# A change to a kernel

A Trainium2 kernel in Tile for eight cores. Each change is traced through the code before it is run; then its result is given, and at the end why.

## The inputs

From the reference program:

~~~python
D_MODEL = 1024
BATCH = 1
SEQ = 1024
DEPTH = 1
D_MIX = D_MODEL
D_FOX = D_MIX // 2
D_RET = D_MIX - D_FOX
FOX_HEADS = 8
FOX_HEAD_DIM = D_FOX // FOX_HEADS
RET_HEADS = 4
RET_HEAD_DIM = D_RET // RET_HEADS
D_FF = 2816
BLOCK_Q = 128
RET_CHUNK = 128
ROPE_BASE = 10000.0
LN_EPS = 1e-5
N_MOD = 9
DEEPNORM_ALPHA = (2.0 * DEPTH) ** 0.25
DEEPNORM_BETA = (8.0 * DEPTH) ** -0.25
FFN_RES_WEIGHT = 0.5
SPLITS = [D_FOX, 2 * D_FOX, 3 * D_FOX, 3 * D_FOX + FOX_HEADS,
          3 * D_FOX + FOX_HEADS + D_RET, 3 * D_FOX + FOX_HEADS + 2 * D_RET,
          3 * D_FOX + FOX_HEADS + 3 * D_RET]
D_IN_PROJ = 3 * D_FOX + FOX_HEADS + 4 * D_RET
kernel_name = "fox_retnet_hymba_macaron_deepnorm_adaln"
_first_inputs = setup_float32
_narrow_inputs = setup_float32
~~~

The reference program's inputs, by name, type and shape, before any split over the cores:

~~~text
x: bfloat16 [1, 1024, 1024]
c: bfloat16 [1, 1024]
w_ada: bfloat16 [1, 1024, 9216]
b_ada: bfloat16 [1, 9216]
ffn1_w_gate: bfloat16 [1, 1024, 2816]
ffn1_w_up: bfloat16 [1, 1024, 2816]
ffn1_w_down: bfloat16 [1, 2816, 1024]
ln1_g: bfloat16 [1, 1024]
ln1_b: bfloat16 [1, 1024]
w_in: bfloat16 [1, 1024, 3592]
fox_b_f: bfloat16 [1, 8]
ret_gn_g: bfloat16 [1, 512]
ret_gn_b: bfloat16 [1, 512]
w_o: bfloat16 [1, 1024, 1024]
ln2_g: bfloat16 [1, 1024]
ln2_b: bfloat16 [1, 1024]
ffn2_w_gate: bfloat16 [1, 1024, 2816]
ffn2_w_up: bfloat16 [1, 1024, 2816]
ffn2_w_down: bfloat16 [1, 2816, 1024]
ln3_g: bfloat16 [1, 1024]
ln3_b: bfloat16 [1, 1024]
~~~

## The kernel

This version passes the check below. Parts that the changes do not touch are left out, as marked.

~~~python
from contextlib import ExitStack
import numpy as np
import ml_dtypes
from concourse import bass, mybir
from concourse.libnrt import (
    PhysicalAddress,
    get_dma_mask_from_physical,
    logical_to_physical_core_id,
)
BF = mybir.dt.bfloat16
F32 = mybir.dt.float32
ALU = mybir.AluOpType
ACTF = mybir.ActivationFunctionType
AX = mybir.AxisListType
POOL = mybir.EngineType.Pool
D = 1024
P = 128
KT = 8
FF = 1408
MT = 11
HD = 64
EPS = 1e-5
ALPHA = 2.0 ** 0.25
NEG = -1e30
FCH = [(0, 256), (256, 384), (640, 384), (1024, 384)]
PE, ACT, DVE, SP = (
# ... lines 27 to 31 left out
PKW = 652
TABW = 288
# ... lines 34 to 47 left out
def const_table():
    i = np.arange(P)
    ident = np.eye(P)
    trineg = np.where(i[None, :] <= i[:, None], 0.0, NEG)
    tri = (i[:, None] <= i[None, :]).astype(np.float64)
    sel = (i[:, None] % 32 == np.arange(4)[None, :]).astype(np.float64)
    t = np.concatenate([ident, tri, trineg, sel], axis=1)
    return t.astype(ml_dtypes.bfloat16)
# ... lines 56 to 77 left out
def phys_of_rank(arm, rank):
    base = arm.logical - arm.logical % 8
    return logical_to_physical_core_id(base + rank, arm.node_id_4, trn_type="TRN2")
def take(mask, taken, n):
    free = [e for e in range(16) if (mask >> e) & 1 and not (taken >> e) & 1]
    assert len(free) >= n, (mask, taken, n)
    return sum(1 << e for e in free[:n])
def fan_out(cc, me, dests, per):
    pinned = {}
    taken = 0
    order = sorted(dests, key=lambda d: bin(get_dma_mask_from_physical(me, d[0])).count("1"))
    for d in order:
        m = take(get_dma_mask_from_physical(me, d[0]), taken, per)
        taken |= m
        pinned[d[0]] = m
    return pinned
# ... lines 94 to 125 left out
def kernel(tc, ins, outs):
# ... lines 127 to 133 left out
    def after(later, earlier):
        tc.add_manual_dep(
            later.ins,
            earlier.ins.name,
            mybir.DependencyInfo(mybir.DependencyClass.Sync, mybir.DependencyReason.DATA),
            reason="paced load",
        )
    with ExitStack() as es:
        sb = es.enter_context(tc.sbuf_pool(name="sb", bufs=1))
        wp = es.enter_context(tc.sbuf_pool(name="wp", bufs=1))
        rp = es.enter_context(tc.sbuf_pool(name="rp", bufs=1))
        wk = es.enter_context(tc.sbuf_pool(name="wk", bufs=1))
        ps = es.enter_context(tc.psum_pool(name="ps", bufs=1))
        def mm(dt=F32, shape=None):
            return ps.tile(shape or [P, 512], dt, name="mmt", tag="mm", bufs=4)
        rm = [rp.tile([P, 8, n], F32, name=f"rm{n}") for n in (16, 24, 32)]
        rpr = [[rp.tile([P, D], BF, name=f"rpr{s}{b}") for b in range(2)] for s in range(2)]
        rpr.append(rpr[0])
        rpk = [rp.tile([P, 4, PKW], BF, name=f"rpk{b}") for b in range(2)]
        rst = [rp.tile([P, 4, 256], BF, name=f"rst{b}") for b in range(2)]
        finall = rp.tile([P, 8, D], BF, name="finall")
        adab = finall[:].rearrange("p a b -> p (a b)")
# ... lines 156 to 161 left out
        def sem():
            return sems.pop(0)
        paced = []
        def wload(out_, in_, lag=2, first=None):
            i = nc.sync.dma_start(out=out_, in_=in_)
            if first is not None:
                after(i, first)
            elif len(paced) >= lag:
                after(i, paced[-lag])
            paced.append(i)
            return i
        cin = sb.tile([P, 1], BF, name="cin")
        nc.sync.dma_start(out=cin[:], in_=ins["c"][0, :].unsqueeze(1))
        ada = sb.tile([P, 2048], BF, name="ada", tag="ff")
        nc.sync.dma_start(out=ada[:], in_=ins["w_ada"][0, :, 0:2048])
        cst = sb.tile([P, 388], BF, name="cst")
# ... lines 178 to 181 left out
        vrow = sb.tile([104, P], BF, name="vrow")
        nc.scalar.dma_start(out=vrow[0:72, :], in_=ins["b_ada"][0, :].rearrange("(a b) -> a b", b=P))
        xr = [sb.tile([P, D], BF, name=f"xr{b}", tag=f"xa{b}") for b in range(2)]
# ... lines 185 to 187 left out
        cact = sb.tile([P, 1], BF, name="cact")
# ... lines 189 to 193 left out
        tab = sb.tile([P, TABW], F32, name="tab")
        nc.scalar.dma_start(out=tab[:], in_=tab_d[bass.ds(pid, 1), :, :].squeeze(0))
        def gu_tile(i):
            return wp.tile([P, 2, KT, FCH[i][1]], BF, name=f"gu{i}", tag=f"gu{i}")
        def load_gu(tag, t, i, first=None, parts=(0, 1)):
            c0, cs = FCH[i]
            for j in parts:
                n = ("gate", "up")[j]
                src = ins[f"{tag}_w_{n}"][0, :, c0 : c0 + cs].rearrange("(k p) c -> p k c", p=P)
                wload(t[:, j, :, :], src, first=first if j == parts[0] else None)
        def lk(gu, j, k, m):
            c = m * P
            for (c0, cs), w in zip(FCH, gu):
                if c0 <= c < c0 + cs:
                    return w[:, j, k, c - c0 : c - c0 + P]
        def load_dn(tag):
            dw = []
            for n in range(2):
                d = wp.tile([P, MT, 512], BF, name=f"dw{n}", tag=f"dw{n}")
                src = ins[f"{tag}_w_down"][0, :, n * 512 : n * 512 + 512].rearrange("(m p) c -> p m c", p=P)
                for m0, m1 in ((0, 6), (6, 11)):
                    wload(d[:, m0:m1, :], src[:, m0:m1, :])
                dw.append(d)
            return dw
        brow = {}
        def load_brow(q):
            for n in ("g", "b"):
                t = sb.tile([P, D], BF, name=f"br{q}{n}", tag=f"br{q % 2}{n}")
                wload(t[:], ins[f"ln{q}_{n}"][0, :].partition_broadcast(P))
                brow[q, n] = t
        gu1 = [gu_tile(i) for i in range(4)]
        load_gu("ffn1", gu1[0], 0, parts=(0,))
        mod = sb.tile([P, 72], F32, name="mod")
        vcol = sb.tile([P, 104], F32, name="vcol")
        c0s = (0, 16, 40, 72)
        def ada_mm(q, src):
            n = c0s[q + 1] - c0s[q]
            p = mm()
            for j in range(n):
                nc.tensor.matmul(p[:, j : j + 1], src[:, j * P : (j + 1) * P], cact[:], start=True, stop=True)
            t = sb.tile([P, n], F32, name=f"adap{q}")
            cp = nc.vector.tensor_copy(t[:], p[:, 0:n])
            s = sem()
            group_send(tc, cc, t[:], s, lambda r: list(range(8)), lambda r: rm[q][:, r, :], 2)
            cc.wait_inc(s, 16, acquire=[rm[q][:]])
            return cp
        def ada_sum(q):
            c0, c1 = c0s[q], c0s[q + 1]
            nc.vector.tensor_reduce(mod[:, c0:c1], rm[q][:].rearrange("p r f -> p f r"), axis=AX.X, op=ALU.add)
            nc.vector.tensor_tensor(mod[:, c0:c1], mod[:, c0:c1], vcol[:, c0:c1], ALU.add)
        gb = {}
        AB = {}
        modb = sb.tile([P, 72], BF, name="modb")
        def gate_rows(q, c0, scale):
            t = sb.tile([P, D], BF, name=f"gb{q}")
            nc.vector.tensor_copy(modb[:, c0 : c0 + 8], mod[:, c0 : c0 + 8])
            for n in range(2):
                p = mm()
                for k in range(4):
                    col = c0 + n * 4 + k
                    nc.tensor.matmul(
                        p[:, k * P : (k + 1) * P],
                        modb[:, col : col + 1].to_broadcast([P, P]),
                        ident,
                        start=True,
                        stop=True,
                    )
                nc.scalar.mul(t[:, n * 512 : (n + 1) * 512], p[:], scale)
            gb[q] = t
        def ln_cols(q, sh, sc, lg):
            a = sb.tile([P, 8], F32, name=f"lnA{q}")
            b = sb.tile([P, 8], F32, name=f"lnB{q}")
            s_ = sb.tile([P, 8], F32, name=f"lnS{q}")
            nc.vector.tensor_scalar(s_[:], mod[:, sc : sc + 8], 1.0, None, ALU.add)
            nc.vector.tensor_tensor(a[:], s_[:], vcol[:, lg : lg + 8], ALU.mult)
            nc.vector.tensor_tensor(b[:], s_[:], vcol[:, lg + 8 : lg + 16], ALU.mult)
            nc.vector.tensor_tensor(b[:], b[:], mod[:, sh : sh + 8], ALU.add)
            AB[q] = (a, b)
# ... lines 272 to 276 left out
        W1 = load_dn("ffn1")
# ... lines 278 to 280 left out
        xT = sb.tile([P, KT, 256], BF, name="xT", tag="hx")
# ... lines 282 to 290 left out
        sc1 = sb.tile([P, 8], F32, name="sc1")
        nc.vector.tensor_scalar(sc1[:], mod[:, 8:16], 1.0, None, ALU.add)
        hT1 = sb.tile([P, KT, 256], BF, name="hT1", tag="hh")
        for k in range(KT):
            if k % 4 != 3:
                nc.vector.tensor_scalar(
                    hT1[:, k, :], xT[:, k, :], sc1[:, k : k + 1], mod[:, k : k + 1], ALU.mult, ALU.add
                )
            else:
                nc.scalar.activation(
                    hT1[:, k, :], xT[:, k, :], ACTF.Identity, bias=mod[:, k : k + 1], scale=sc1[:, k : k + 1]
                )
        diag = sb.tile([P, 10, P], BF, name="diag")
        m01 = sb.tile([P, 10], BF, name="m01")
        nc.gpsimd.memset(adab[:, 7168:8192], 0.0)
        nc.gpsimd.tensor_copy(m01[:], tab[:, 268:278])
        for c in range(10):
            nc.gpsimd.tensor_scalar(diag[:, c, :], ident, tab[:, 268 + c : 269 + c], None, ALU.mult)
        lfx = []
        for b in range(2):
            t = sb.tile([P, 2, 4, 32], BF, name=f"lfx{b}")
            nc.gpsimd.memset(t[:], 0.0)
            lfx.append(t)
            nc.gpsimd.tensor_scalar(xr[b][:], xr[b][:], ALPHA, None, ALU.mult)
        ff1 = sb.tile([P, MT, 256], BF, name="ff1", tag="ff")
        for m in range(MT):
            if m == 9:
                ada_mm(1, adab[:, 0:3072])
            p = mm()
            for j in range(2):
                for k in range(KT):
                    nc.tensor.matmul(
                        p[:, j * 256 : j * 256 + 256], lk(gu1, j, k, m), hT1[:, k, :], start=k == 0, stop=k == KT - 1
                    )
            t = wk.tile([P, 256], BF, name="sil", bufs=3)
            nc.scalar.activation(t[:], p[:, 0:256], ACTF.Silu)
            nc.vector.tensor_tensor(ff1[:, m, :], t[:], p[:, 256:512], ALU.mult)
        wi = ins["w_in"][0, :, :].rearrange("(k p) c -> p k c", p=P)
        win = []
        for i, (parts, n) in enumerate(
            (
# ... lines 332 to 336 left out
        ):
            t = wp.tile([P, KT, n], BF, name=f"win{i}", tag=f"gu{i}")
# ... lines 339 to 344 left out
        gnb = sb.tile([P, 2, 256], BF, name="gnb")
        nc.sync.dma_start(out=gnb[:, 0, :], in_=ins["ret_gn_g"][0, :].partition_broadcast(P))
        nc.sync.dma_start(out=gnb[:, 1, :], in_=ins["ret_gn_b"][0, :].partition_broadcast(P))
        bfc = sb.tile([P, 4], BF, name="bfc")
        nc.sync.dma_start(out=bfc[:], in_=ins["fox_b_f"][0, bass.ds(hp * 4, 4)].partition_broadcast(P))
        wo = wp.tile([P, 4, D], BF, name="wo")
# ... lines 351 to 356 left out
        def rsqrt_half(v, n):
            y = wk.tile([P, n], F32, name=f"rsq{n}", bufs=2)
            t = wk.tile([P, n], F32, name=f"rst{n}", bufs=2)
# ... lines 360 to 371 left out
        class Red:
            def __init__(self, stage, b, resid):
                self.stage, self.b, self.resid = stage, b, resid
                self.s = wk.tile([P, D], BF, name="spart", bufs=2)
                self.y = wk.tile([P, D], BF, name="ysum", bufs=2)
                self.rv = rpr[stage][b]
                self.st = wk.tile([P, 2, 6], F32, name="bnst", bufs=2)
                self.halves = []
            def part(self, n, nmm, lhs, rhs):
                p = mm()
                for i in range(nmm):
                    nc.tensor.matmul(p[:], lhs(i), rhs(i, n), start=i == 0, stop=i == nmm - 1)
                sl = slice(n * 512, (n + 1) * 512)
                nc.vector.tensor_tensor(self.s[:, sl], p[:], gb[self.stage][:, sl], ALU.mult)
                sm = sem()
                pair_send(tc, cc, self.rv[:, sl], self.s[:, sl], sm)
                cc.wait_inc(sm, 16, acquire=[self.rv[:, sl]])
                nc.vector.tensor_tensor(self.y[:, sl], self.resid[:, sl], self.s[:, sl], ALU.add)
            def half_norm(self, n):
                sl = slice(n * 512, (n + 1) * 512)
                nc.vector.tensor_tensor(self.y[:, sl], self.y[:, sl], self.rv[:, sl], ALU.add)
                nc.vector.bn_stats(self.st[:, n, :], self.y[:, sl])
                self.halves.append(n)
            def norm(self, cols=None):
                y, st = self.y, self.st
                for n in range(2):
                    if n not in self.halves:
                        self.half_norm(n)
                ag = wk.tile([P, 2], F32, name="bnag", bufs=2)
                nc.vector.bn_aggr(ag[:], st[:].rearrange("p a b -> p (a b)"))
                v = wk.tile([P, 1], F32, name="vhalf", bufs=2)
                nc.vector.tensor_scalar(v[:], ag[:, 1:2], 0.5, 0.5 * EPS, ALU.mult, ALU.add)
                r = rsqrt_half(v, 1)
                w = D if cols is None else 512
                z = wk.tile([P, w], BF, name="zn", bufs=2, tag="zn" if cols is None else "qkraw")
                src = y[:] if cols is None else y[:, cols]
                nc.vector.tensor_scalar(z[:], src, ag[:, 0:1], r[:], ALU.subtract, ALU.mult)
                return z
        def next_h(q, b, z, hT):
            A, B = AB[q]
            dv, ac = (0, 1, 2, 3, 4), (5, 6, 7)
            pp = {}
            for ks in (dv, ac):
                p = mm(BF, [P, KT, P])
                for k in ks:
                    nc.tensor.transpose(p[:, k, :], z[:, k * P : (k + 1) * P], ident)
                pp[ks] = p
            for k in dv:
                nc.vector.tensor_scalar(
                    hT[:, k, b * P : (b + 1) * P], pp[dv][:, k, :], A[:, k : k + 1], B[:, k : k + 1], ALU.mult, ALU.add
                )
            for k in ac:
                nc.scalar.activation(
                    hT[:, k, b * P : (b + 1) * P], pp[ac][:, k, :], ACTF.Identity, bias=B[:, k : k + 1], scale=A[:, k : k + 1]
                )
        def affine(dst, z, q):
            nc.vector.tensor_tensor(dst, z[:], brow[q, "g"][:], ALU.mult)
            nc.vector.tensor_tensor(dst, dst, brow[q, "b"][:], ALU.add)
        def scale_brow(q):
            for n in ("g", "b"):
                nc.vector.tensor_scalar(brow[q, n][:], brow[q, n][:], ALPHA, None, ALU.mult)
        ada_sum(1)
        gate_rows(0, 16, 0.5)
        ln_cols(0, 24, 32, 72)
        hT2 = sb.tile([P, KT, 256], BF, name="hT2", tag="hx")
        x2 = [sb.tile([P, D], BF, name=f"x2{b}") for b in range(2)]
        R = [Red(0, b, xr[b]) for b in range(2)]
        for b in range(2):
            for n in range(2):
                R[b].part(
                    n, MT, lambda i, b=b: ff1[:, i, b * P : (b + 1) * P], lambda i, n: W1[n][:, i, :]
                )
            if b == 0:
                scale_brow(1)
                ada_mm(2, adab[:, 3072:7168])
                R[0].half_norm(0)
                R[0].half_norm(1)
        zA = R[0].norm()
        next_h(0, 0, zA, hT2)
        ada_sum(2)
        ln_cols(1, 48, 56, 88)
        affine(x2[0][:], zA, 1)
        W2 = load_dn("ffn2")
        qT, pk, rqT, rv, stt, sgs, rgx = [], [], [], [], [], [], []
        for b in range(2):
            pk.append(sb.tile([P, PKW], BF, name=f"pk{b}"))
            qT.append(sb.tile([P, 2, P], BF, name=f"qT{b}"))
            rqT.append(sb.tile([P, 2, 2, P], BF, name=f"rqkT{b}"))
            rv.append(sb.tile([P, 256], BF, name=f"rv{b}"))
            rgx.append(sb.tile([P, 256], BF, name=f"rgx{b}"))
            stt.append(sb.tile([P, 256], BF, name=f"st{b}"))
            sgs.append(sb.tile([P, 2, 256], BF, name=f"sg{b}"))
        def vaug(t):
            return t[:, 256:516].rearrange("p (h d) -> p h d", h=4)
        for b in range(2):
            nc.gpsimd.memset(vaug(pk[b])[:, :, 64:65], 1.0)
        qrs = [None, None]
        quad = lambda r: [2 * q + r % 2 for q in range(4)]
        def hs(b, k):
            return hT2[:, k, b * P : (b + 1) * P]
        def ip1(b):
            p1 = mm()
            for k in range(KT):
                nc.tensor.matmul(p1[:, 0:260], hs(b, k), wvl[:, k, :], start=k == 0, stop=k == KT - 1)
            xl = wk.tile([P, 4], F32, name="xl")
            nc.vector.tensor_tensor(xl[:], p1[:, 256:260], bfc[:], ALU.add)
            nlf = wk.tile([P, 4], F32, name="nlf")
            nc.scalar.activation(nlf[:], xl[:], ACTF.Softplus, scale=-1.0)
            nc.scalar.copy(vaug(pk[b])[:, :, 0:64], p1[:, 0:256].rearrange("p (h d) -> p h d", h=4))
            lp = pk[b][:, 516:524].rearrange("p (s h) -> p s h", s=2)
            nc.vector.tensor_copy(lp[:, 0, :], nlf[:])
            nc.vector.tensor_tensor(lp[:, 1, :], nlf[:], lp[:, 0, :], ALU.subtract)
            for s in range(2):
                nc.vector.tensor_copy(lfx[b][:, s, :, 0:4], lp[:, s, :].unsqueeze(1).to_broadcast([P, 4, 4]))
        def ip2(b):
            pkb = pk[b]
            p2 = mm()
            for j in (2, 3, 0, 1):
                for k in range(KT):
                    nc.tensor.matmul(
                        p2[:, j * P : (j + 1) * P], wqk[:, k, j * P : (j + 1) * P], hs(b, k), start=k == 0, stop=k == KT - 1
                    )
            pn = mm()
            for s in range(2):
                nc.tensor.matmul(
                    pn[:, 0:128], lfx[b][:, s, :, :].rearrange("p a b -> p (a b)"), tri, start=s == 0, stop=s == 1
                )
            nc.scalar.copy(pkb[:, 0:256], p2[:, 256:512])
            ncv = pkb[:, 524:652]
            nc.vector.tensor_copy(ncv, pn[:, 0:128])
            for o in (32, 96):
                nc.vector.tensor_tensor(ncv[o : o + 32, :], pn[o : o + 32, 0:128], ncv[o : o + 32, :], ALU.subtract)
            sm = sem()
            group_send(
                tc, cc, pkb[:], sm, quad,
                (lambda r: rpk[0][:, r // 2, :]) if b == 0 else (lambda r: rpk[1][:, 3 - r // 2, :]),
                4,
            )
            cc.wait_inc(sm, 16, acquire=[rpk[b][:]])
            nc.scalar.mul(qT[b][:].rearrange("p a b -> p (a b)"), p2[:, 0:256], HD**-0.5)
        def ip3(b):
            p3 = mm()
            for k in range(KT):
                nc.tensor.matmul(p3[:], hs(b, k), wrq[:, k, :], start=k == 0, stop=k == KT - 1)
            qk = wk.tile([P, 4, P], BF, name="qkraw", bufs=2)
            nc.scalar.copy(qk[:, 0:2, :].rearrange("p a b -> p (a b)"), p3[:, 0:256])
            for hh in range(2):
                nc.scalar.mul(
                    qk[:, 2 + hh, :], p3[:, 256 + hh * P : 384 + hh * P], tab[:, 256 + 2 * b + hh : 257 + 2 * b + hh]
                )
            cosb = tab[:, b * 128 : b * 128 + 64].unsqueeze(1).to_broadcast([P, 4, 64])
            sinb = tab[:, b * 128 + 64 : b * 128 + 128].unsqueeze(1).to_broadcast([P, 4, 64])
            qr = wk.tile([P, 4, P], BF, name="qrot", bufs=2)
            t1, t2 = qk[:, :, 0:64], qk[:, :, 64:128]
            for eng, tag, u, w, op, o in (
                (nc.vector, "rtd", t1, t2, ALU.subtract, qr[:, :, 0:64]),
                (nc.gpsimd, "rtp", t2, t1, ALU.add, qr[:, :, 64:128]),
            ):
                ta = wk.tile([P, 4, 64], F32, name=tag + "a")
                tb = wk.tile([P, 4, 64], F32, name=tag + "b")
                eng.tensor_tensor(ta[:], u, cosb, ALU.mult)
                eng.tensor_tensor(tb[:], w, sinb, ALU.mult)
                eng.tensor_tensor(o, ta[:], tb[:], op)
            qrs[b] = qr
        def ip4(b):
            p4 = mm()
            for k in range(KT):
                nc.tensor.matmul(p4[:], hs(b, k), wrv[:, k, :], start=k == 0, stop=k == KT - 1)
            nc.scalar.copy(rv[b][:], p4[:, 0:256])
            nc.scalar.copy(rgx[b][:], p4[:, 256:512])
        def ip5(b):
            qr = qrs[b]
            pst = mm()
            for hh in range(2):
                nc.tensor.matmul(
                    pst[:, hh * P : (hh + 1) * P], qr[:, 2 + hh, :], rv[b][:, hh * P : (hh + 1) * P], start=True, stop=True
                )
            pt = mm(BF, [P, 4, P])
            for j in range(4):
                nc.tensor.transpose(pt[:, j, :], qr[:, j, :], ident)
            nc.scalar.copy(stt[b][:], pst[:, 0:256])
            sm = sem()
            group_send(
                tc, cc, stt[b][:], sm, quad,
                (lambda r: rst[0][:, r // 2, :]) if b == 0 else (lambda r: rst[1][:, 3 - r // 2, :]),
                4,
            )
            cc.wait_inc(sm, 16, acquire=[rst[b][:]])
            nc.vector.tensor_copy(rqT[b][:].rearrange("p a b c -> p (a b) c"), pt[:])
        def gate(b):
            t = wk.tile([P, 256], F32, name="tnh", tag="rtda")
            nc.scalar.activation(t[:], rgx[b][:], ACTF.Tanh, scale=0.5)
            sg = wk.tile([P, 256], BF, name="sgt", bufs=2)
            nc.vector.scalar_tensor_tensor(sg[:], t[:], 1.0, rgx[b][:], ALU.add, ALU.mult)
            nc.gpsimd.tensor_tensor(sgs[b][:, 0, :], sg[:], gnb[:, 0, :], ALU.mult)
            nc.gpsimd.tensor_tensor(sgs[b][:, 1, :], sg[:], gnb[:, 1, :], ALU.mult)
        mixs = [sb.tile([P, 512], BF, name=f"mix{b}") for b in range(2)]
        mixT = [sb.tile([P, 4, P], BF, name=f"mixT{b}") for b in range(2)]
        slots = [[(0, c) for c in range(3)], [(0, c) for c in range(4)] + [(1, c) for c in range(3)]]
        runs = [[(0, 3, 0)], [(0, 4, 0), (4, 3, 1)]]
        class Att:
            def __init__(self, b):
                self.b = b
                self.ns = len(slots[b])
                self.sp, self.pe, self.pT = {}, {}, {}
                self.po = None
            def bias(self):
                b, ns = self.b, self.ns
                mo = 3 * b
                pt = mm()
                for c in range(ns - 1, -1, -1):
                    t, s_ = slots[b][c]
                    w = m01[:, mo + c : mo + c + 1].to_broadcast([P, P])
                    for s in range(2):
                        nc.tensor.matmul(
                            pt[:, 0 : 4 * (c + 1)],
                            w,
                            rpk[t][:, s_, 516 + 4 * s : 520 + 4 * s].unsqueeze(1).to_broadcast([P, c + 1, 4]),
                            start=c == ns - 1 and s == 0,
                            stop=c == 0 and s == 1,
                        )
                bo = wk.tile([P, 8, 4], F32, name="bo", bufs=2)
                nc.vector.memset(bo[:, ns, :], 0.0)
                nc.vector.scalar_tensor_tensor(
                    bo[:, 0:ns, :],
                    pt[:, 0 : 4 * ns].rearrange("p (c h) -> p c h", h=4),
                    -1.0,
                    tab[:, 278 + mo : 278 + mo + ns].unsqueeze(2).to_broadcast([P, ns, 4]),
                    ALU.mult,
                    ALU.add,
                )
                self.bo = bo
            def score(self, h):
                b, ns = self.b, self.ns
                pr, ho = h // 2, (h % 2) * 64
                q = qT[b][ho : ho + 64, pr, :]
                sp = ps.tile([P, 8, P], F32, name="spt", tag="s", bufs=2)
                sel = cst[ho : ho + 64, 384 + h : 385 + h].to_broadcast([64, P])
                o = sp[:, ns, :]
                nc.tensor.matmul(o, ident, trineg, start=True, stop=False)
                nc.tensor.matmul(o, q, pk[b][ho : ho + 64, pr * P : (pr + 1) * P], start=False, stop=False)
                nc.tensor.matmul(o, sel, pk[b][ho : ho + 64, 524:652], start=False, stop=True)
                for s0, n, t in runs[b]:
                    o = sp[:, s0 : s0 + n, :]
                    nc.tensor.matmul(o, q, rpk[t][ho : ho + 64, 0:n, pr * P : (pr + 1) * P], start=True, stop=False)
                    nc.tensor.matmul(o, sel, rpk[t][ho : ho + 64, 0:n, 524:652], start=False, stop=True)
                bo = self.bo
                mx = wk.tile([P, 8], F32, name="mx", bufs=2)
                nc.vector.tensor_reduce(mx[:, 0 : ns + 1], sp[:, 0 : ns + 1, :], axis=AX.X, op=ALU.max)
                nc.vector.tensor_tensor(mx[:, 0 : ns + 1], mx[:, 0 : ns + 1], bo[:, 0 : ns + 1, h], ALU.add)
                m1 = wk.tile([P, 1], F32, name="m1", bufs=2)
                nc.vector.tensor_reduce(m1[:], mx[:, 0 : ns + 1], axis=AX.X, op=ALU.max)
                nb = wk.tile([P, 8], F32, name="nb", bufs=2)
                nc.vector.tensor_scalar(nb[:, 0 : ns + 1], bo[:, 0 : ns + 1, h], m1[:], None, ALU.subtract)
                pe = wk.tile([P, 8, P], BF, name="pexp", bufs=2)
                for c in range(ns + 1):
                    nc.scalar.activation(
                        pe[:, c, :], sp[:, c, :], ACTF.Exp, bias=nb[:, c : c + 1]
                    )
                self.pe[h] = pe
            def turn(self, h):
                ns = self.ns
                pe = self.pe[h]
                pT = wk.tile([P, 8, P], BF, name="pT", bufs=2)
                for c0 in range(0, ns + 1, 4):
                    ptp = mm(BF, [P, 8, P])
                    for c in range(4):
                        nc.tensor.transpose(ptp[:, c, :], pe[:, c0 + c, :], ident)
                    (nc.scalar.copy if c0 == 0 else nc.vector.tensor_copy)(pT[:, c0 : c0 + 4, :], ptp[:, 0:4, :])
                self.pT[h] = pT
            def value(self, h):
                b, ns = self.b, self.ns
                if self.po is None:
                    self.po = mm()
                for c in range(ns + 1):
                    v = (
                        pk[b][:, 256 + h * 65 : 321 + h * 65]
                        if c == ns
                        else rpk[slots[b][c][0]][:, slots[b][c][1], 256 + h * 65 : 321 + h * 65]
                    )
                    nc.tensor.matmul(
                        self.po[:, h * 65 : (h + 1) * 65], self.pT[h][:, c, :], v, start=c == 0, stop=c == ns
                    )
            def finish(self):
                b, ns = self.b, self.ns
                den = wk.tile([P, 4], F32, name="den", bufs=2)
                po = self.po[:, 0:260].rearrange("p (h d) -> p h d", h=4)
                nc.vector.reciprocal(den[:], po[:, :, 64])
                nc.vector.tensor_tensor(
                    mixs[b][:, 0:256].rearrange("p (h d) -> p h d", h=4),
                    po[:, :, 0:64],
                    den[:].unsqueeze(2).to_broadcast([P, 4, 64]),
                    ALU.mult,
                )
        sTs, states = [None, None], [None, None]
        def ret_state(b):
            sl = slots[b]
            psS = mm()
            for c, (t, s_) in enumerate(sl):
                nc.tensor.matmul(
                    psS[:, 0:256], diag[:, 3 * b + c, :], rst[t][:, s_, :], start=c == 0, stop=c == len(sl) - 1
                )
            psT = mm()
            for hh in range(2):
                nc.tensor.matmul(
                    psT[:, hh * P : (hh + 1) * P], rqT[b][:, 1, hh, :], rqT[b][:, 0, hh, :], start=True, stop=True
                )
            state = wk.tile([P, 2, P], BF, name="state", bufs=2)
            nc.scalar.copy(state[:].rearrange("p a b -> p (a b)"), psS[:, 0:256])
            sT = wk.tile([P, 2, P], BF, name="sTm", bufs=2)
            nc.vector.tensor_tensor(
                sT[:], psT[:, 0:256].rearrange("p (a b) -> p a b", a=2), tri.unsqueeze(1).to_broadcast([P, 2, P]), ALU.mult
            )
            sTs[b], states[b] = sT, state
        def ret_out(b):
            sT, state = sTs[b], states[b]
            pro = mm()
            for hh in range(2):
                o = pro[:, hh * P : (hh + 1) * P]
                nc.tensor.matmul(o, sT[:, hh, :], rv[b][:, hh * P : (hh + 1) * P], start=True, stop=False)
                nc.tensor.matmul(o, rqT[b][:, 0, hh, :], state[:, hh, :], start=False, stop=True)
            ag = wk.tile([P, 2, 2], F32, name="gag", bufs=2)
            sts = []
            for hh in range(2):
                st = wk.tile([P, 6], F32, name="gst", bufs=2)
                nc.vector.bn_stats(st[:], pro[:, hh * P : (hh + 1) * P])
                sts.append(st)
            for hh in range(2):
                nc.vector.bn_aggr(ag[:, hh, :], sts[hh][:])
            v = wk.tile([P, 2], F32, name="gr", bufs=2)
            nc.vector.tensor_tensor(v[:], ag[:, :, 1], tab[:, 264 + 2 * b : 266 + 2 * b], ALU.mult)
            nc.vector.tensor_scalar(v[:], v[:], 0.5 * EPS, None, ALU.add)
            r = rsqrt_half(v, 2)
            nc.vector.tensor_tensor(r[:], r[:], tab[:, 260 + 2 * b : 262 + 2 * b], ALU.mult)
            z = wk.tile([P, 256], BF, name="gnz", bufs=2)
            for hh in range(2):
                nc.vector.tensor_scalar(
                    z[:, hh * P : (hh + 1) * P],
                    pro[:, hh * P : (hh + 1) * P],
                    ag[:, hh, 0:1],
                    r[:, hh : hh + 1],
                    ALU.subtract,
                    ALU.mult,
                )
            nc.gpsimd.tensor_tensor(z[:], z[:], sgs[b][:, 0, :], ALU.mult)
            nc.gpsimd.tensor_tensor(mixs[b][:, 256:512], z[:], sgs[b][:, 1, :], ALU.add)
        def mix_turn(b):
            for j in (2, 0):
                p = mm(BF, [P, 4, P])
                for i in range(2):
                    nc.tensor.transpose(p[:, i, :], mixs[b][:, (j + i) * P : (j + i + 1) * P], ident)
                (nc.vector.tensor_copy if j == 0 else nc.scalar.copy)(mixT[b][:, j : j + 2, :], p[:, 0:2, :])
        def mix_out(b):
            r = Red(1, b, x2[b])
            for n in range(2):
                r.part(n, 4, lambda i: mixT[b][:, i, :], lambda i, n: wo[:, i, n * 512 : n * 512 + 512])
            return r
        ip1(0)
        ip2(0)
        zB = R[1].norm()
        ip3(0)
        next_h(0, 1, zB, hT2)
        ip4(0)
        nc.gpsimd.tensor_scalar(gnb[:], gnb[:], 0.5, None, ALU.mult)
        ip1(1)
        ip5(0)
        gate_rows(1, 40, 1.0)
        affine(x2[1][:], zB, 1)
        ip2(1)
        ip3(1)
        scale_brow(2)
        load_brow(3)
        ip4(1)
        gu2 = [gu_tile(i) for i in range(4)]
        for i in range(4):
            load_gu("ffn2", gu2[i], i)
        hT3 = sb.tile([P, KT, 256], BF, name="hT3", tag="hh")
        x3 = [sb.tile([P, D], BF, name=f"x3{b}", tag=f"xa{b}") for b in range(2)]
        A_, B_ = Att(0), Att(1)
        A_.bias()
        A_.score(0)
        ip5(1)
        gate(0)
        A_.score(1)
        ret_state(0)
        A_.turn(0)
        A_.score(2)
        gate(1)
        A_.value(0)
        ret_out(0)
        A_.turn(1)
        A_.score(3)
        A_.value(1)
        B_.bias()
        A_.turn(2)
        B_.score(0)
        A_.value(2)
        A_.turn(3)
        ret_state(1)
        A_.value(3)
        A_.finish()
        B_.score(1)
        mix_turn(0)
        B_.turn(0)
        RA = mix_out(0)
        B_.score(2)
        B_.value(0)
        ret_out(1)
        B_.turn(1)
        B_.score(3)
        B_.value(1)
        B_.turn(2)
        zA = RA.norm()
        B_.value(2)
        next_h(1, 0, zA, hT3)
        B_.turn(3)
        B_.value(3)
        B_.finish()
        mix_turn(1)
        RB = mix_out(1)
        gate_rows(2, 64, 0.5)
        affine(x3[0][:], zA, 2)
        ff2 = sb.tile([P, MT, 256], BF, name="ff2", tag="ff")
        def gate_up(b, pair):
            m0 = 2 * pair
            nm = min(2, MT - m0)
            p = mm()
            for i in range(nm):
                for j in range(2):
                    for k in range(KT):
                        nc.tensor.matmul(
                            p[:, (j * nm + i) * P : (j * nm + i + 1) * P],
                            lk(gu2, j, k, m0 + i),
                            hT3[:, k, b * P : (b + 1) * P],
                            start=k == 0,
                            stop=k == KT - 1,
                        )
            t = wk.tile([P, 256], BF, name="sil", bufs=3)
            w = nm * P
            nc.scalar.activation(t[:, 0:w], p[:, 0:w], ACTF.Silu)
            nc.vector.tensor_tensor(
                ff2[:, m0 : m0 + nm, b * P : (b + 1) * P],
                t[:, 0:w].rearrange("p (a b) -> p a b", a=nm),
                p[:, w : 2 * w].rearrange("p (a b) -> p a b", a=nm),
                ALU.mult,
            )
        def down(b):
            r = Red(2, b, x3[b])
            for n in range(2):
                r.part(n, MT, lambda i: ff2[:, i, b * P : (b + 1) * P], lambda i, n: W2[n][:, i, :])
            return r
        hcols = bass.ds(hp * 512, 512)
        def final(b, z):
            nc.vector.tensor_tensor(z[:], z[:], brow[3, "g"][:, hcols], ALU.mult)
            nc.vector.tensor_tensor(z[:], z[:], brow[3, "b"][:, hcols], ALU.add)
            sm = sem()
            fb = finall[:, 4 * b : 4 * b + 4, :]
            for arm in tc.SwitchCoreId([POOL], n=256):
                me, rank = arm.pa.phys, arm.logical % 8
                ph = phys_of_rank(arm, 0)
                pa = PhysicalAddress.from_phys(ph)
                slot = 4 * b + (rank // 2 if b == 0 else 3 - rank // 2)
                c0 = rank % 2 * 512
                cc.remote_dma_fused(
                    [
                        bass.RemoteDMATransfer(
                            dma_engine_mask=take(get_dma_mask_from_physical(me, ph), 0, 8),
                            src=z[:],
                            dst=bass.Dst(finall[:, slot, c0 : c0 + 512], rid=pa.rid, pnc=pa.pnc, write_sem=sm.sem),
                        )
                    ]
                )
                if rank == 0:
                    cc.wait_inc(sm, 64, acquire=[fb])
            nc.sync.dma_start(out=out[0, 512 * b : 512 * b + 512, :].rearrange("(s p) c -> p s c", p=P), in_=fb)
        for i in range(2):
            gate_up(0, i)
        zB = RB.norm()
        for i in range(2, 4):
            gate_up(0, i)
        next_h(1, 1, zB, hT3)
        for i in range(4, 6):
            gate_up(0, i)
        affine(x3[1][:], zB, 2)
        RA = down(0)
        for i in range(3):
            gate_up(1, i)
        zA = RA.norm(hcols)
        for i in range(3, 5):
            gate_up(1, i)
        final(0, zA)
        gate_up(1, 5)
        RB = down(1)
        final(1, RB.norm(hcols))
~~~

## The check

Each version is built for the chip and then run in the instruction-level simulator with its race detector on. The run must end, and the outputs must be finite and agree with the reference within bounds. A version can fail by a data race, a semaphore race, a deadlock, NaN or inf, wrong values, a read of memory that it has not written, or a refusal by the build. The simulator fills memory that was never written with NaN and refuses most reads of bytes that still belong to an earlier tile. Tile gives a tile its slot at its first write; tiles of one tag take their slots in the order in which the code first writes them, while other ready work may be reordered; a deadlock over slots is found when the kernel is built.

## Change 1, to the kernel above

~~~diff
--- before.py
+++ after.py
@@ -313,8 +313,8 @@
             lfx.append(t)
             nc.gpsimd.tensor_scalar(xr[b][:], xr[b][:], ALPHA, None, ALU.mult)
         ff1 = sb.tile([P, MT, 256], BF, name="ff1", tag="ff")
-        for m in range(MT):
-            if m == 9:
+        for m in range(9):
+            if m == 8:
                 ada_mm(1, adab[:, 0:3072])
             p = mm()
             for j in range(2):
@@ -325,6 +325,33 @@
             t = wk.tile([P, 256], BF, name="sil", bufs=3)
             nc.scalar.activation(t[:], p[:, 0:256], ACTF.Silu)
             nc.vector.tensor_tensor(ff1[:, m, :], t[:], p[:, 256:512], ALU.mult)
+        def gate_up(gu, hT, ff, b, m0, nm, tanh):
+            p = mm()
+            for i in range(nm):
+                for j in range(2):
+                    for k in range(KT):
+                        nc.tensor.matmul(
+                            p[:, (j * nm + i) * P : (j * nm + i + 1) * P],
+                            lk(gu, j, k, m0 + i),
+                            hT[:, k, b * P : (b + 1) * P],
+                            start=k == 0,
+                            stop=k == KT - 1,
+                        )
+            w = nm * P
+            t = wk.tile([P, 256], BF, name="sil", bufs=3)
+            if tanh:
+                th = wk.tile([P, 256], F32, name="tng", bufs=2)
+                nc.scalar.activation(th[:, 0:w], p[:, 0:w], ACTF.Tanh, scale=0.5)
+                nc.vector.scalar_tensor_tensor(t[:, 0:w], th[:, 0:w], 1.0, p[:, 0:w], ALU.add, ALU.mult)
+            else:
+                nc.scalar.activation(t[:, 0:w], p[:, 0:w], ACTF.Silu)
+            nc.vector.tensor_tensor(
+                ff[:, m0 : m0 + nm, b * P : (b + 1) * P],
+                t[:, 0:w].rearrange("p (a b) -> p a b", a=nm),
+                p[:, w : 2 * w].rearrange("p (a b) -> p a b", a=nm),
+                ALU.mult,
+            )
+        gate_up(gu1, hT1, ff1, 0, 9, 2, False)
         wi = ins["w_in"][0, :, :].rearrange("(k p) c -> p k c", p=P)
         win = []
         for i, (parts, n) in enumerate(
@@ -390,8 +417,8 @@
             def half_norm(self, n):
                 sl = slice(n * 512, (n + 1) * 512)
                 nc.vector.tensor_tensor(self.y[:, sl], self.y[:, sl], self.rv[:, sl], ALU.add)
-                nc.vector.bn_stats(self.st[:, n, :], self.y[:, sl])
                 self.halves.append(n)
+                return nc.vector.bn_stats(self.st[:, n, :], self.y[:, sl])
             def norm(self, cols=None):
                 y, st = self.y, self.st
                 for n in range(2):
@@ -436,21 +463,17 @@
         hT2 = sb.tile([P, KT, 256], BF, name="hT2", tag="hx")
         x2 = [sb.tile([P, D], BF, name=f"x2{b}") for b in range(2)]
         R = [Red(0, b, xr[b]) for b in range(2)]
-        for b in range(2):
-            for n in range(2):
-                R[b].part(
-                    n, MT, lambda i, b=b: ff1[:, i, b * P : (b + 1) * P], lambda i, n: W1[n][:, i, :]
-                )
-            if b == 0:
-                scale_brow(1)
-                ada_mm(2, adab[:, 3072:7168])
-                R[0].half_norm(0)
-                R[0].half_norm(1)
+        def down1(b, n):
+            R[b].part(n, MT, lambda i: ff1[:, i, b * P : (b + 1) * P], lambda i, n: W1[n][:, i, :])
+        down1(0, 0)
+        down1(0, 1)
+        gate_up(gu1, hT1, ff1, 1, 9, 2, False)
+        scale_brow(1)
+        R[0].half_norm(0)
+        down1(1, 0)
         zA = R[0].norm()
         next_h(0, 0, zA, hT2)
-        ada_sum(2)
-        ln_cols(1, 48, 56, 88)
-        affine(x2[0][:], zA, 1)
+        down1(1, 1)
         W2 = load_dn("ffn2")
         qT, pk, rqT, rv, stt, sgs, rgx = [], [], [], [], [], [], []
         for b in range(2):
@@ -469,6 +492,7 @@
         quad = lambda r: [2 * q + r % 2 for q in range(4)]
         def hs(b, k):
             return hT2[:, k, b * P : (b + 1) * P]
+        nlfs = [None, None]
         def ip1(b):
             p1 = mm()
             for k in range(KT):
@@ -478,25 +502,30 @@
             nlf = wk.tile([P, 4], F32, name="nlf")
             nc.scalar.activation(nlf[:], xl[:], ACTF.Softplus, scale=-1.0)
             nc.scalar.copy(vaug(pk[b])[:, :, 0:64], p1[:, 0:256].rearrange("p (h d) -> p h d", h=4))
+            nlfs[b] = nlf
+        def ip1b(b):
+            nlf = nlfs[b]
             lp = pk[b][:, 516:524].rearrange("p (s h) -> p s h", s=2)
             nc.vector.tensor_copy(lp[:, 0, :], nlf[:])
             nc.vector.tensor_tensor(lp[:, 1, :], nlf[:], lp[:, 0, :], ALU.subtract)
             for s in range(2):
                 nc.vector.tensor_copy(lfx[b][:, s, :, 0:4], lp[:, s, :].unsqueeze(1).to_broadcast([P, 4, 4]))
         def ip2(b):
-            pkb = pk[b]
             p2 = mm()
             for j in (2, 3, 0, 1):
                 for k in range(KT):
                     nc.tensor.matmul(
                         p2[:, j * P : (j + 1) * P], wqk[:, k, j * P : (j + 1) * P], hs(b, k), start=k == 0, stop=k == KT - 1
                     )
+            nc.scalar.copy(pk[b][:, 0:256], p2[:, 256:512])
+            nc.scalar.mul(qT[b][:].rearrange("p a b -> p (a b)"), p2[:, 0:256], HD**-0.5)
+        def ip2b(b):
+            pkb = pk[b]
             pn = mm()
             for s in range(2):
                 nc.tensor.matmul(
                     pn[:, 0:128], lfx[b][:, s, :, :].rearrange("p a b -> p (a b)"), tri, start=s == 0, stop=s == 1
                 )
-            nc.scalar.copy(pkb[:, 0:256], p2[:, 256:512])
             ncv = pkb[:, 524:652]
             nc.vector.tensor_copy(ncv, pn[:, 0:128])
             for o in (32, 96):
@@ -508,7 +537,6 @@
                 4,
             )
             cc.wait_inc(sm, 16, acquire=[rpk[b][:]])
-            nc.scalar.mul(qT[b][:].rearrange("p a b -> p (a b)"), p2[:, 0:256], HD**-0.5)
         def ip3(b):
             p3 = mm()
             for k in range(KT):
@@ -590,17 +618,21 @@
                             start=c == ns - 1 and s == 0,
                             stop=c == 0 and s == 1,
                         )
-                bo = wk.tile([P, 8, 4], F32, name="bo", bufs=2)
-                nc.vector.memset(bo[:, ns, :], 0.0)
+                bo = wk.tile([P, ns, 4], F32, name="bo", bufs=2)
                 nc.vector.scalar_tensor_tensor(
-                    bo[:, 0:ns, :],
+                    bo[:],
                     pt[:, 0 : 4 * ns].rearrange("p (c h) -> p c h", h=4),
                     -1.0,
                     tab[:, 278 + mo : 278 + mo + ns].unsqueeze(2).to_broadcast([P, ns, 4]),
                     ALU.mult,
                     ALU.add,
                 )
-                self.bo = bo
+                bm = wk.tile([P, ns, 4], BF, name="bm", bufs=2)
+                nc.vector.tensor_copy(bm[:], bo[:])
+                for o in (32, 96):
+                    r = slice(o, o + 32)
+                    nc.vector.tensor_tensor(bm[r, :, :], bo[r, :, :], bm[r, :, :], ALU.subtract)
+                self.bm = bm
             def score(self, h):
                 b, ns = self.b, self.ns
                 pr, ho = h // 2, (h % 2) * 64
@@ -614,20 +646,20 @@
                 for s0, n, t in runs[b]:
                     o = sp[:, s0 : s0 + n, :]
                     nc.tensor.matmul(o, q, rpk[t][ho : ho + 64, 0:n, pr * P : (pr + 1) * P], start=True, stop=False)
-                    nc.tensor.matmul(o, sel, rpk[t][ho : ho + 64, 0:n, 524:652], start=False, stop=True)
-                bo = self.bo
-                mx = wk.tile([P, 8], F32, name="mx", bufs=2)
-                nc.vector.tensor_reduce(mx[:, 0 : ns + 1], sp[:, 0 : ns + 1, :], axis=AX.X, op=ALU.max)
-                nc.vector.tensor_tensor(mx[:, 0 : ns + 1], mx[:, 0 : ns + 1], bo[:, 0 : ns + 1, h], ALU.add)
-                m1 = wk.tile([P, 1], F32, name="m1", bufs=2)
-                nc.vector.tensor_reduce(m1[:], mx[:, 0 : ns + 1], axis=AX.X, op=ALU.max)
-                nb = wk.tile([P, 8], F32, name="nb", bufs=2)
-                nc.vector.tensor_scalar(nb[:, 0 : ns + 1], bo[:, 0 : ns + 1, h], m1[:], None, ALU.subtract)
+                    nc.tensor.matmul(o, sel, rpk[t][ho : ho + 64, 0:n, 524:652], start=False, stop=False)
+                    nc.tensor.matmul(
+                        o,
+                        cst[ho : ho + 64, 384:385].to_broadcast([64, P]),
+                        self.bm[ho : ho + 64, s0 : s0 + n, h].unsqueeze(2).to_broadcast([64, n, P]),
+                        start=False,
+                        stop=True,
+                    )
+                nm = wk.tile([P, 1], F32, name="nm", bufs=2)
+                nc.vector.tensor_reduce(
+                    nm[:], sp[:, 0 : ns + 1, :].rearrange("p c k -> p (c k)"), axis=AX.X, op=ALU.max, negate=True
+                )
                 pe = wk.tile([P, 8, P], BF, name="pexp", bufs=2)
-                for c in range(ns + 1):
-                    nc.scalar.activation(
-                        pe[:, c, :], sp[:, c, :], ACTF.Exp, bias=nb[:, c : c + 1]
-                    )
+                nc.scalar.activation(pe[:, 0 : ns + 1, :], sp[:, 0 : ns + 1, :], ACTF.Exp, bias=nm[:])
                 self.pe[h] = pe
             def turn(self, h):
                 ns = self.ns
@@ -727,94 +759,87 @@
                 r.part(n, 4, lambda i: mixT[b][:, i, :], lambda i, n: wo[:, i, n * 512 : n * 512 + 512])
             return r
         ip1(0)
+        R[1].half_norm(0)
+        R[1].half_norm(1)
         ip2(0)
         zB = R[1].norm()
+        ip1b(0)
         ip3(0)
+        ip2b(0)
+        ip4(0)
         next_h(0, 1, zB, hT2)
-        ip4(0)
-        nc.gpsimd.tensor_scalar(gnb[:], gnb[:], 0.5, None, ALU.mult)
+        ip5(0)
+        nc.vector.tensor_scalar(gnb[:], gnb[:], 0.5, None, ALU.mult)
+        ada_mm(2, adab[:, 3072:7168])
         ip1(1)
-        ip5(0)
-        gate_rows(1, 40, 1.0)
+        affine(x2[0][:], zA, 1)
+        ip1b(1)
         affine(x2[1][:], zB, 1)
+        load_brow(3)
         ip2(1)
+        ip2b(1)
+        A_, B_ = Att(0), Att(1)
+        A_.bias()
+        A_.score(0)
+        ada_sum(2)
+        ln_cols(1, 48, 56, 88)
         ip3(1)
-        scale_brow(2)
-        load_brow(3)
+        A_.score(1)
         ip4(1)
         gu2 = [gu_tile(i) for i in range(4)]
         for i in range(4):
             load_gu("ffn2", gu2[i], i)
-        hT3 = sb.tile([P, KT, 256], BF, name="hT3", tag="hh")
-        x3 = [sb.tile([P, D], BF, name=f"x3{b}", tag=f"xa{b}") for b in range(2)]
-        A_, B_ = Att(0), Att(1)
-        A_.bias()
-        A_.score(0)
-        ip5(1)
-        gate(0)
-        A_.score(1)
-        ret_state(0)
         A_.turn(0)
         A_.score(2)
-        gate(1)
         A_.value(0)
-        ret_out(0)
+        gate_rows(1, 40, 1.0)
+        ip5(1)
         A_.turn(1)
         A_.score(3)
         A_.value(1)
+        ret_state(0)
+        gate(0)
+        A_.turn(2)
+        A_.value(2)
         B_.bias()
-        A_.turn(2)
+        ret_out(0)
+        A_.turn(3)
         B_.score(0)
-        A_.value(2)
-        A_.turn(3)
-        ret_state(1)
         A_.value(3)
         A_.finish()
+        gate(1)
         B_.score(1)
         mix_turn(0)
+        RA = mix_out(0)
         B_.turn(0)
-        RA = mix_out(0)
         B_.score(2)
         B_.value(0)
-        ret_out(1)
+        ret_state(1)
         B_.turn(1)
         B_.score(3)
         B_.value(1)
+        RA.half_norm(0)
+        RA.half_norm(1)
+        scale_brow(2)
+        hT3 = sb.tile([P, KT, 256], BF, name="hT3", tag="hh")
+        x3 = [sb.tile([P, D], BF, name=f"x3{b}", tag=f"xa{b}") for b in range(2)]
+        zA = RA.norm()
+        ret_out(1)
         B_.turn(2)
-        zA = RA.norm()
+        next_h(1, 0, zA, hT3)
         B_.value(2)
-        next_h(1, 0, zA, hT3)
         B_.turn(3)
+        ff2 = sb.tile([P, MT, 256], BF, name="ff2", tag="ff")
+        def gu(b, pair):
+            gate_up(gu2, hT3, ff2, b, 2 * pair, min(2, MT - 2 * pair), True)
+        gu(0, 0)
         B_.value(3)
         B_.finish()
+        gu(0, 1)
         mix_turn(1)
+        gate_rows(2, 64, 0.25)
         RB = mix_out(1)
-        gate_rows(2, 64, 0.5)
         affine(x3[0][:], zA, 2)
-        ff2 = sb.tile([P, MT, 256], BF, name="ff2", tag="ff")
-        def gate_up(b, pair):
-            m0 = 2 * pair
-            nm = min(2, MT - m0)
-            p = mm()
-            for i in range(nm):
-                for j in range(2):
-                    for k in range(KT):
-                        nc.tensor.matmul(
-                            p[:, (j * nm + i) * P : (j * nm + i + 1) * P],
-                            lk(gu2, j, k, m0 + i),
-                            hT3[:, k, b * P : (b + 1) * P],
-                            start=k == 0,
-                            stop=k == KT - 1,
-                        )
-            t = wk.tile([P, 256], BF, name="sil", bufs=3)
-            w = nm * P
-            nc.scalar.activation(t[:, 0:w], p[:, 0:w], ACTF.Silu)
-            nc.vector.tensor_tensor(
-                ff2[:, m0 : m0 + nm, b * P : (b + 1) * P],
-                t[:, 0:w].rearrange("p (a b) -> p a b", a=nm),
-                p[:, w : 2 * w].rearrange("p (a b) -> p a b", a=nm),
-                ALU.mult,
-            )
         def down(b):
             r = Red(2, b, x3[b])
             for n in range(2):
@@ -843,23 +868,33 @@
                 )
                 if rank == 0:
                     cc.wait_inc(sm, 64, acquire=[fb])
-            nc.sync.dma_start(out=out[0, 512 * b : 512 * b + 512, :].rearrange("(s p) c -> p s c", p=P), in_=fb)
+            return fb
+        def store(b, fb):
+            return nc.sync.dma_start(
+                out=out[0, 512 * b : 512 * b + 512, :].rearrange("(s p) c -> p s c", p=P), in_=fb
+            )
+        for i in range(2, 4):
+            gu(0, i)
+        RB.half_norm(0)
+        RB.half_norm(1)
+        zB = RB.norm()
+        gu(0, 4)
+        next_h(1, 1, zB, hT3)
+        gu(0, 5)
+        RA = down(0)
+        affine(x3[1][:], zB, 2)
         for i in range(2):
-            gate_up(0, i)
-        zB = RB.norm()
-        for i in range(2, 4):
-            gate_up(0, i)
-        next_h(1, 1, zB, hT3)
-        for i in range(4, 6):
-            gate_up(0, i)
-        affine(x3[1][:], zB, 2)
-        RA = down(0)
-        for i in range(3):
-            gate_up(1, i)
+            gu(1, i)
+        RA.half_norm(0)
+        RA.half_norm(1)
         zA = RA.norm(hcols)
-        for i in range(3, 5):
-            gate_up(1, i)
-        final(0, zA)
-        gate_up(1, 5)
+        gu(1, 2)
+        fA = final(0, zA)
+        for i in range(3, 6):
+            gu(1, i)
         RB = down(1)
-        final(1, RB.norm(hcols))
+        RB.half_norm(0)
+        last = RB.half_norm(1)
+        after(store(0, fA), last)
+        zB = RB.norm(hcols)
+        store(1, final(1, zB))
~~~

### Trace

1. Hunks in order.
 - FF1 loop: `range(9)`, `ada_mm(1)` at m == 8.
 - New `gate_up(gu, hT, ff, b, m0, nm, tanh)`: mm tag, `sil`, new wk tile `tng` ([P,256] F32, bufs=2). Called for b=0, m 9–10 of `ff1`.
 - `half_norm` returns its `bn_stats`.
 - Stage 0: `down1`; b=1 of m 9–10 after the `win` loads; `ada_mm(2)`, `ada_sum(2)`, `ln_cols(1)` and an affine leave.
 - `ip1`/`ip1b` and `ip2`/`ip2b` split.
 - `bias`: `bo` is [P,ns,4], new `bm` BF. `score`: third matmul per run, one negated max `nm`, one Exp; `mx`, `m1`, `nb` go.
 - Schedule reordered; `gnb` scaling moves to DVE; gate 2 scale becomes 0.25.
 - `final` returns `fb`; `store` is separate, the first one after `last`.

2. FF1 coverage. Trips m=0, 4, 8 write `ff1[:, m, :]` at all 256 columns. `gate_up(..., 0, 9, 2, False)` writes m 9–10, columns 0:128; the b=1 call writes 128:256. `down1(0, n)` reads only columns 0:128, and `down1(1, 0)` follows the b=1 call. PSUM columns `(j * nm + i) * P` reach 384+128=512, one bank; each group stops before the next starts. All 11 planes are written before use.

3. Does the late b=1 call deadlock over slots? m=9 has c=1152, so `lk` picks `gu1[3]`, tag `gu3`. The `win` tile of tag `gu3` is written earlier in the code, so its load waits for the later matmuls. Those need `hT1`, earlier mm tiles, and evacuations by `gb[0]`. `gb[0]` needs `ada_sum(1)`, whose product was sent at m == 8. `W1` was loaded before `win`. None of these needs `win[3]`. `scale_brow(1)` stands after `gate_up`. No cycle.

4. Other reused slots. `W2 = load_dn("ffn2")` follows `down1(1, 1)`, the last read of `W1`. `load_brow(3)` takes tag `br1` of brow 1; both `affine(x2[...], 1)` calls precede it. `nlf` has one slot: `ip1b(0)` reads it before `ip1(1)` writes the next. `hT3` replaces `hT1` long after its last read.

5. `ada_mm(2)` reads `adab` 3072:7168, which is `finall` slots 3–6. Can a peer's `final` overwrite rank 0's slots first? Every peer's `ada_sum(2)` needs rank 0's `rm[2]` part, sent after those matmuls, and `next_h(1, ...)` on each peer uses `ln_cols(1)`. `final` therefore follows. `gate_rows(1)` and `gate_rows(2)` stand after `ada_sum(2)`. `group_send` is left out, but its call is unchanged.

6. `ip2b` sends all of `pkb`: 0:256 from `ip2`, 256:516 from `ip1` and the ones memset, 516:524 from `ip1b`, 524:652 from itself. All are written before the send, as calls run `ip1, ip2, ip1b, ip2b` for b=0 and `ip1, ip1b, ip2, ip2b` for b=1.

7. The bias by matmul. `sel` column 0 is one where i % 32 == 0. For ho=0 the sum is `bm` row 0 (high part) plus row 32 (remainder); for ho=64, rows 64 and 96. Are the rows of `bo` equal? `pt` is: its weights `w` are one column broadcast over all outputs. The `tab` term is in `core_table`, left out; it acts as a slot mask. Both matmul operands start at ho with 64 rows. The moving operand is n*128, at most 512.

8. PSUM in `score`. For ns=3 the diagonal group closes in slot 3, then the run's start clears bits on slots 0–3; slot 3 is not accumulated again and its data stays. For ns=7, run (4,3,1) shares a bank with slot 7 in the same closed manner. The Trainium skill's PSUM page says only the bits are cleared. The max covers 4 or 8 slots, the Exp the same, and `turn` reads exactly those. `bias=nm[:]` carries minus the maximum.

9. `tanh=True` gives `(th+1)*p`, twice Silu; `gate_rows(2, 64, 0.25)` halves it back. The STT has one PSUM input. `pexp`: score(2) follows turn(0), B.score(0) follows A.turn(2). `pT`: turn(2) follows value(0). While `po` is live three mm slots remain, and `next_h` needs two. `store(0, fA)` waits for a DVE instruction that does not need the store.

10. Space, since `tng` costs 2×1024 bytes. Sizes are rounded to 32 B per partition.
 - rp: rm 2304, rpr 8192, rpk 10432, rst 4096, finall 16384: 41408.
 - wp: gu 8192+3×12288=45056, dw 22528, wo 8192: 75776.
 - sb: ff 5632, xa 4096, br 8192, gb 6144, hx 4096, hh 4096, x2 4096, diag 2560, pk 2624, rqT 2048, sg 2048, mix and mixT 4096; qT, rv, rgx, st, lfx and gnb at 1024 each, 6144; tab 1152, cst 800; the small ones (vrow, mod, vcol, adap, modb, ln columns, cin, cact, sc1, m01, bfc) 1760: 59584.
 - wk before: spart, ysum, zn, pexp and pT at 4096 each, 20480; rotary temporaries 4096; qkraw and qrot 4096; sil 1536; state, sTm, sgt and gnz 4096; small ones 1280: 35584.
 The old total is 212352.

11. The Trainium skill's SBUF page gives 224 KiB less 16 KiB of scratch, about 208 KiB, or 212992 bytes. The old kernel leaves 640 bytes, with tiles in the omitted parts able only to add. The change adds `tng` 2048, `bm` 128 and `nm` 64, and drops `mx`, `m1` and `nb`, 192 together; `bo` still rounds to 128 per slot. The new total is 214400, which is 1408 above. `tng` has a tag of its own, so it shares no slot.

12. Weighing. Order, slots, coverage and arithmetic close in steps 2–9. The remaining fault is the space: `th = wk.tile([P, 256], F32, name="tng", bufs=2)` pushes the sum past the usable size, and that would be met at the build. The uncertainty is whether the limit is exactly 208 KiB; the page says "about". The forecast is a refusal for lack of space.

Verdict before the run: the build refuses it (chance of passing: 42 in 100).

### Result

The version was refused by the build.

~~~text
ValueError: Not enough space for pool "wk" with 36.75 kb per partition, max_allocated=0 in MemoryType.SB. There was 35.21875 kb per partition left
Pool allocated at kernel.py:169
~~~

## Trying a fix

Steps 10 to 12 found it: the message asks 36.75 kb for "wk" with 35.21875 kb left, 1568 bytes short, and `tng` adds 2048. One buffer frees only 1024, so a repair reuses two idle 1024-byte slots, `rtda` and `rtdb`.

~~~diff
--- before.py
+++ after.py
@@ -341,5 +341,5 @@
             t = wk.tile([P, 256], BF, name="sil", bufs=3)
             if tanh:
-                th = wk.tile([P, 256], F32, name="tng", bufs=2)
+                th = wk.tile([P, 256], F32, name="tng", tag=("rtda", "rtdb")[m0 // 2 % 2])
                 nc.scalar.activation(th[:, 0:w], p[:, 0:w], ACTF.Tanh, scale=0.5)
                 nc.vector.scalar_tensor_tensor(t[:, 0:w], th[:, 0:w], 1.0, p[:, 0:w], ALU.add, ALU.mult)
~~~

The pool falls from 37632 to 35584 bytes, 480 below the 36064 left. The last `ip3` and `gate` precede the first `gu`, and each `th` is released by its own DVE read, so no slot cycle appears. The six pairs alternate the two tags. The remaining risk is a fault that the space error hid: the bias by matmul, `negate=True`, or the reordered exchanges, none of which has run yet. Chance of passing: 76 in 100.

The patched version passed the check.

The run confirms the space arithmetic and shows that nothing the refusal hid fails the check; the patched version was not run on a chip. The patch cures the fault: two `th` buffers remain and the new schedule is kept. What it gives up is a pair of slots of their own: `th` on `rtda` now waits for the readers of the rotary tile and of `tnh`, and on `rtdb` for those of the rotary tile. The idle Pool pair `rtpa` and `rtpb` has the same size and would fit as well; that choice was not run.

## Why change 1 failed

The deciding rule comes from the message: the sum over a pool's tags, slots times the padded size of the tag's largest tile, must fit what the other pools leave. A tile whose name is its only tag adds slots of its own, even while equal slots of other tags stand idle.

Before the change the feed-forward wrote Silu straight into `sil`, and `tnh` of `gate` shared `rtda`, so no fp32 temporary needed further room.

On a chip. The build refuses this version, so no program exists and nothing reaches a chip.

The trace in hindsight. Steps 10 and 11 decided it. Step 11 is false in "leaves 640 bytes" and "1408 above": the message gives 480 spare and 1568 short. Step 10's "35584" for the old `wk` is right: 34.75 × 1024.

Step 12's doubt about "about" 208 KiB is settled as far as the refusal. The closures of steps 2 to 9 were not run in the refused version; steps 3, 5, 7 and 9 rest partly on unprinted lines. The patched version passed with those lines.

To carry over. When a change adds a tile under a new tag in a nearly full SBUF, add its slots times padded bytes to the pool sums and set them against the usable space, after first looking for a tag with slots at least as large, idle by then, that it could share.
